# A change to a kernel

A Trainium2 kernel in raw Bass. Each change is traced through the code before it is run; then its result is given, and at the end why.

## The inputs

From the reference program:

~~~python
D_MODEL = 1024
BATCH = 1
SEQ = 512
DEPTH = 1
MEM_LEN = 256
ATT_W = D_MODEL // 2
ATT_HD = 64
ATT_HEADS = ATT_W // ATT_HD
DILATED = ((128, 1), (512, 4), (2048, 16))
BLK = 128
ML_W = D_MODEL // 2
ML_HEADS = 4
ML_HD = ML_W // ML_HEADS
CHUNK = 128
CONV_K = 4
MIX_W = ATT_W + ML_W
SPLITS = [ATT_W, 2 * ATT_W, 3 * ATT_W, 3 * ATT_W + 2 * ML_W, 3 * ATT_W + 3 * ML_W, 3 * ATT_W + 4 * ML_W]
W_IN = 3 * ATT_W + 4 * ML_W + 2 * ML_HEADS
XA_HEADS = 4
XA_HD = D_MODEL // XA_HEADS
D_FF = ((8 * D_MODEL // 3 + 255) // 256) * 256
REL_BUCKETS = 32
REL_MAX_DIST = 2048
ALPHA = (2 * DEPTH) ** 0.25
BETA = (8 * DEPTH) ** -0.25
LN_EPS = 1e-5
NEG = -1e30
kernel_name = 'hymba_dilated_mlstm_macaron_deepnorm'
_drawn_inputs = setup_inputs
def setup_inputs(seed: int = 0) -> dict:
    key = jax.random.key(seed)
    ks = jax.random.split(key, 20)
    f32 = jnp.float32
    nrm = lambda k, shape, scale: jax.random.normal(k, shape, f32) * scale
    return {
        'x': nrm(ks[0], (BATCH, SEQ, D_MODEL), 1.0),
        'mem': nrm(ks[1], (BATCH, MEM_LEN, D_MODEL), 1.0),
        'rel_bias': nrm(ks[2], (REL_BUCKETS, ATT_HEADS), 0.1),
        'ln_g': 1.0 + nrm(ks[3], (DEPTH, 4, D_MODEL), 0.02),
        'ln_b': nrm(ks[4], (DEPTH, 4, D_MODEL), 0.02),
        'ffn_w_gate': nrm(ks[5], (DEPTH, 2, D_MODEL, D_FF), D_MODEL ** -0.5),
        'ffn_w_up': nrm(ks[6], (DEPTH, 2, D_MODEL, D_FF), D_MODEL ** -0.5),
        'ffn_w_down': nrm(ks[7], (DEPTH, 2, D_FF, D_MODEL), BETA * D_FF ** -0.5),
        'w_in': nrm(ks[8], (DEPTH, D_MODEL, W_IN), D_MODEL ** -0.5),
        'conv_w': nrm(ks[9], (DEPTH, CONV_K, 2 * ML_W), CONV_K ** -0.5),
        'conv_b': nrm(ks[10], (DEPTH, 2 * ML_W), 0.02),
        'ig_bias': nrm(ks[11], (DEPTH, ML_HEADS), 0.1),
        'fg_bias': jnp.linspace(3.0, 6.0, ML_HEADS, dtype=f32)[None] + nrm(ks[12], (DEPTH, ML_HEADS), 0.1),
        'ml_norm_g': 1.0 + nrm(ks[13], (DEPTH, ML_W), 0.02),
        'w_out': nrm(ks[14], (DEPTH, MIX_W, D_MODEL), BETA * MIX_W ** -0.5),
        'xq_w': nrm(ks[15], (DEPTH, D_MODEL, D_MODEL), D_MODEL ** -0.5),
        'xkv_w': nrm(ks[16], (DEPTH, D_MODEL, 2 * D_MODEL), D_MODEL ** -0.5),
        'xo_w': nrm(ks[17], (DEPTH, D_MODEL, D_MODEL), BETA * D_MODEL ** -0.5),
    }
def setup_inputs(seed=0):
    import zlib
    import numpy as np
    out = dict(_drawn_inputs(seed))
    spreads = {}
    factors = {'rel_bias': 8.0, 'conv_b': 8.0, 'ig_bias': 8.0, 'ml_norm_g': 8.0}
    for name, (base, spread) in spreads.items():
        noise = np.random.default_rng([zlib.crc32(name.encode()), seed]).standard_normal(out[name].shape)
        drawn = base * np.exp(spread * noise) if base else spread * noise
        out[name] = __import__('jax').numpy.asarray(drawn.astype(out[name].dtype))
    for name, factor in factors.items():
        out[name] = (out[name] * factor).astype(out[name].dtype)
    return out
~~~

## The kernel

This version passes the check below. Parts that the changes do not touch are left out, as marked.

~~~python
import math
from contextlib import ExitStack
import concourse.bass as bass
from concourse import mybir
F32 = mybir.dt.float32
F32R = mybir.dt.float32r
ALU = mybir.AluOpType
ACT = mybir.ActivationFunctionType
AXX = mybir.AxisListType.X
P = 128
LN_EPS = 1e-5
ALPHA = 2 ** 0.25
# ... lines 13 to 19 left out
class Steps:
    def __init__(self, eng, sem):
        self.eng, self.sem, self.base, self.k = eng, sem, 0, 0
# ... lines 23 to 25 left out
    def link(self, ins):
        self.inc(ins)
        self.eng.wait_ge(self.sem, self.base + self.k)
    def enter(self, i, per):
        self.outer = self.base + self.k
        self.base, self.k = self.outer + i * per, 0
    def leave(self, rounds, per):
        assert self.k == per, (self.k, per)
        self.base, self.k = self.outer + rounds * per, 0
def macaron_layer(nc, x, mem, rel_bias, ln_g, ln_b, w_gate, w_up, w_down, w_in, conv_w, conv_b,
                  ig_bias, fg_bias, ml_g, w_out, xq_w, xkv_w, xo_w, onehot, lnm, bias_rows, out):
    S, D = x.shape[1], x.shape[2]
    FF = w_gate.shape[3]
    KT = D // P
    NB = S // P
    MB = mem.shape[1] // P
    FT = FF // P
    AH = rel_bias.shape[1]
    AW = D // 2
    HD = AW // AH
    PAIRS = AH // 2
    MH = ig_bias.shape[1]
    MW = D // 2
    XH = 4
# ... lines 50 to 55 stand in the diff
    assert FT % 3 == 1 and (FT - TAIL) % SPL == 0 and SPL == 2 * RAW
    U_VA = 3 * FT
    U_QK = U_VA + 4
    U_C0 = U_QK + 2 * PAIRS
    U_VM = U_C0 + 2
    U_C1 = U_VM + 4
    U_OM = U_C1 + 2
    U_C2 = U_OM + 4
    U_XK = U_C2 + 4
    U_WO = U_XK + KT
    U_XV = U_WO + KT
    U_XQ = U_XV + KT
    U_XO = U_XQ + KT
    U_F2 = U_XO + KT
    U_END = U_F2 + 3 * FT
    U_FFN = [0, U_F2]
    SPLIT_STEPS = [9, 10, 12, 13]
    DOWN = [(2 * FT, FT, 0), (U_WO, KT, FT), (U_XO, KT, FT + KT), (U_F2 + 2 * FT, FT, FT + 2 * KT)]
    U_CONV = [U_C0, U_C0 + 1, U_C1, U_C1 + 1, U_C2, U_C2 + 1, U_C2 + 2, U_C2 + 3]
# ... lines 75 to 82 left out
    with ctx:
        KB = 1024
        start = -(-nc.sbuf_base // 64) * 64
        size = (nc.sbuf_usable_end - start) // 64 * 64 - 64
        ctx.enter_context(nc.sbuf_tensor("slab", [P, (size + start - nc.sbuf_base) // 4], F32))
        cursor = [start]
        def at(name, shape, offset, dt=F32):
            return nc.alloc_sbuf_tensor_at(name, shape, dt, offset=offset)
        def sb(name, shape, dt=F32):
            n = 4
            for s in shape[1:]:
                n *= s
            t = at(name, shape, cursor[0], dt)
            cursor[0] += -(-n // 32) * 32
            assert cursor[0] <= start + size, "SBUF is full"
            return t
        xn = sb("xn", [P, NB, D])
        whi = [sb(f"whi{s}", [P, D], F32R) for s in range(SPL)]
        wlo = [sb(f"wlo{s}", [P, D], F32R) for s in range(SPL)]
        raw = [sb(f"raw{s}", [P, D]) for s in range(RAW)]
# ... lines 103 to 112 stand in the diff
        nmax = sb("nmax", [P, NA])
        rsum = sb("rsum", [P, NA])
        rinv = sb("rinv", [P, NA])
        acol = sb("acol", [P, NB, MH])
        emin = sb("emin", [P, NB, MH])
        den = sb("den", [P, NB])
        hst = sb("hst", [P, NB, 6])
        hmv = sb("hmv", [P, MH, NB, 2])
        hrs = sb("hrs", [P, MH, NB])
        xsum = sb("xsum", [P, NB, 2])
        nmean = sb("nmean", [P, NB])
        sqsum = sb("sqsum", [P, NB])
        rstd = sb("rstd", [P, NB])
        eps_col = sb("eps_col", [P, 1])
        gb_at = cursor[0]
        gb = at("gb", [P, 2, D], gb_at)
        craw = [at(f"craw{s}", [P, S + CK - 1], gb_at + s * 2080) for s in range(2)]
        cy = [at(f"cy{s}", [P, S], gb_at + 4160 + s * 2048) for s in range(2)]
        cursor[0] += 4160 + 4096
        hs_at = cursor[0]
        hhi = [at(f"hhi{s}", [P, S], hs_at + s * 4 * KB, F32R) for s in range(SPL)]
        hlo = [at(f"hlo{s}", [P, S], hs_at + s * 4 * KB + 2 * KB, F32R) for s in range(SPL)]
# ... lines 135 to 140 stand in the diff
        wb = [at(f"wb{s}", [P, S], hs_at + (8 + 2 * s) * KB) for s in range(2)]
        lg = [at(f"lg{s}", [P, S], hs_at + (18 + 2 * s) * KB) for s in range(3)]
        cursor[0] += 24 * KB
        ar = cursor[0]
        XTF = [0, ar + 121 * KB // 2]
        xth = [at("xth0", [P, KT, S], ar, F32R), at("xth1", [P, KT, S], ar + 32 * KB, F32R),
               at("xth2", [P, KT, S], ar, F32R), at("xth3", [P, KT, S], XTF[1], F32R)]
        xtl = [at("xtl0", [P, KT, S], ar + 16 * KB, F32R), at("xtl1", [P, KT, S], ar + 48 * KB, F32R),
               at("xtl2", [P, KT, S], ar + 16 * KB, F32R), at("xtl3", [P, KT, S], XTF[1] + 16 * KB, F32R)]
        hb = [at("h0", [P, FT * S], ar + 32 * KB), at("h1", [P, FT * S], ar)]
        eg = [[at(f"eg0_{s}", [P, S], ar + (76 + 2 * s) * KB) for s in range(3)],
              [at(f"eg1_{s}", [P, S], ar + (44 + 2 * s) * KB) for s in range(3)]]
        mt = [None, at("mt1", [P, KT * S], ar), at("mt2", [P, KT * S], ar + 32 * KB)]
        r_ig, r_f, r_a, r_e, r_one, r_sum = (at(f"gate_row{s}", [MH, S], ar + (2 + 2 * s) * KB) for s in range(6))
        qk = [at(f"qk{s}", [P, S], ar + (16 + 2 * s) * KB) for s in range(4)]
        om = at("om", [P, NB, MW], ar + 24 * KB)
        pt = [at(f"pt{s}", [P, S], ar + (64 + 2 * s) * KB) for s in range(PTS)]
        ob = [at(f"ob{s}", [P, NB, P], ar + (74 + 2 * s if s < 2 else 52 + 2 * s) * KB) for s in range(MH)]
# ... lines 159 to 164 stand in the diff
        xpt = [at(f"xpt{s}", [P, MB, S], ar + (56 + 4 * s) * KB) for s in range(2)]
        xp = [at(f"xp{s}", [P, MB * P], ar + (64 + s) * KB) for s in range(3)]
        vmem = at("vmem", [P, MB, D], ar + 72 * KB)
        qx = [at(f"qx{s}", [P, S], ar + (80 + 2 * s) * KB) for s in range(4)]
        squares = [at(f"squares{n}", [P, D], ar + (64 if n < 2 else 32) * KB) for n in range(4)]
        centered = [at(f"centered{n}", [P, D], ar + (68 if n < 2 else 36) * KB) for n in range(4)]
        cursor[0] += 185 * KB // 2
        assert cursor[0] <= start + size, (cursor[0], start + size)
        ps = [ctx.enter_context(nc.psum_tensor(f"ps{b}", [P, 512], F32)) for b in range(8)]
        def sem(name):
            return ctx.enter_context(nc.semaphore(name))
        x_in = [sem(f"x_in{b}") for b in range(NB)]
        raw_in = [sem(f"raw_in{s}") for s in range(RAW)]
        wb_in = [sem(f"wb_in{s}") for s in range(2)]
        small_in = sem("small_in")
        mem_in = sem("mem_in")
        gb_in = sem("gb_in")
        scr_out = sem("scr_out")
        row_out = sem("row_out")
        pool_ok = sem("pool_ok")
        pool_step = sem("pool_step")
        hi_done = sem("hi_done")
        lo_done = sem("lo_done")
        unit_used = sem("unit_used")
        hhi_done = sem("hhi_done")
        hlo_done = sem("hlo_done")
        wg_hi_done = sem("wg_hi_done")
        wg_done = sem("wg_done")
        eg_ready = sem("eg_ready")
        h_done = sem("h_done")
        grp_done = sem("grp_done")
        acc_done = sem("acc_done")
        mean_done = sem("mean_done")
        rstd_done = sem("rstd_done")
        ln_done = sem("ln_done")
        out_ready = sem("out_ready")
        xtr_done = sem("xtr_done")
        xhi_done = sem("xhi_done")
        xlo_done = sem("xlo_done")
# ... lines 204 to 212 stand in the diff
        gcol_ready = sem("gcol_ready")
        acol_done = sem("acol_done")
        emin_done = sem("emin_done")
        lg_ready = sem("lg_ready")
        lg_done = sem("lg_done")
        nmax_done = sem("nmax_done")
        p_done = sem("p_done")
        tr_done = sem("tr_done")
        pt_done = sem("pt_done")
        pv_done = sem("pv_done")
        o_done = sem("o_done")
        ot_done = sem("ot_done")
        mt_ev = sem("mt_ev")
        conv_y = sem("conv_y")
        conv_tanh_done = sem("conv_tanh_done")
        conv_out = sem("conv_out")
        om_done = sem("om_done")
        gb_ready = sem("gb_ready")
# ... lines 231 to 253 left out
        v_step = sem("v_step")
        block = ctx.enter_context(nc.Block())
        @block.sync
        def _(sp):
# ... lines 258 to 295 left out
            def rows4(u, c0):
                v = w_in[0, :, c0:c0 + 512].rearrange("(k p) c -> p k c", p=P)
                for t in range(4):
                    load(u + t, v[:, 2 * t:2 * t + 2, :])
            def conv_pair(h):
                load(U_CONV[2 * h], cols(w_in[0], 3 * AW + h * P))
                load(U_CONV[2 * h + 1], cols(w_in[0], 3 * AW + MW + h * P))
            rows4(U_VA, 2 * AW)
            for p in range(PAIRS):
                load(U_QK + 2 * p, cols(w_in[0], p * P))
                load(U_QK + 2 * p + 1, cols(w_in[0], AW + p * P))
            conv_pair(0)
            rows4(U_VM, 3 * AW + 2 * MW)
            conv_pair(1)
            rows4(U_OM, 3 * AW + 3 * MW)
            conv_pair(2)
            conv_pair(3)
            for t in range(KT):
                load(U_XK + t, cols(xkv_w[0], t * P))
            for k in range(KT):
                load(U_WO + k, w_out[0, k * P:(k + 1) * P, :])
            for k in range(KT):
                load(U_XV + k, xkv_w[0, k * P:(k + 1) * P, D:2 * D])
            for t in range(KT):
                load(U_XQ + t, cols(xq_w[0], t * P))
            for k in range(KT):
                load(U_XO + k, xo_w[0, k * P:(k + 1) * P, :])
            ffn(1)
            for b in range(NB):
                for h in range(2):
                    c = slice(h * 512, h * 512 + 512)
                    sp.wait_ge(out_ready, 2 * b + h + 1)
                    sp.dma_start(out[0, b * P:(b + 1) * P, c], xn[:, b, c]).then_inc(row_out, 16)
            sp.wait_ge(row_out, 16 * 2 * NB)
        @block.gpsimd
# ... lines 331 to 336 stand in the diff
            nc.gpsimd.affine_select(out=sel[:, :, :], in_=sel[:, :, :], compare_op=ALU.not_equal, fill=1.0,
                                    base=0, pattern=[[-1, MH], [0, P]], channel_multiplier=1).then_inc(pool_ok, 1)
            pool.dma_start(crow[0:CK * KT, :], conv_w[0].rearrange("j (c p) -> (j c) p", p=P)).then_inc(small_in, 16)
            pool.dma_start(crow[CK * KT:, :], conv_b[0].rearrange("(c p) -> c p", p=P)).then_inc(small_in, 16)
            pool.dma_start(oh_sb[:, :], onehot).then_inc(small_in, 16)
            pool.dma_start(relb[:, :], rel_bias).then_inc(small_in, 16)
            pool.dma_start(lnm_sb[:, :], lnm).then_inc(small_in, 16)
# ... lines 344 to 350 stand in the diff
                pool.dma_start(gb[:, 1, :], ln_b[0, n].partition_broadcast(P)).then_inc(gb_in, 16)
            load_gb(0)
            pool.wait_ge(brow_done, 1)
            pool.dma_start(bias_rows, tb_sb[:, :].unsqueeze(1).to_broadcast([AH, P, DIST])).then_inc(scr_out, 16)
            pool.wait_ge(scr_out, 16)
            pool.wait_ge(unit_used, U_VA)
            for h in range(AH):
                if h >= 2:
                    pool.wait_ge(lg_done, NB * (h - 1))
                src = bass.AP(bias_rows.tensor, h * P * DIST + P - 1, [[DIST - 1, P], [1, S]])
                pool.dma_start(wb[h % 2][:, :], src).then_inc(wb_in[h % 2], 16)
            pool.wait_ge(pv_done, NA)
            pool.dma_start(memn[:, :, :], mem[0].rearrange("(b p) d -> p b d", p=P)).then_inc(mem_in, 16)
            for h in range(MH):
                for j in range(NB):
                    pool.wait_ge(e_done, NB * h + j + 1)
                    blk = ew[j % 2][:, 0:P]
                    nc.gpsimd.affine_select(out=blk, in_=blk, compare_op=ALU.is_ge, fill=0.0, base=0,
# ... lines 369 to 376 left out
        def _(pe):
# ... lines 378 to 380 left out
            def three(dst, lh, ll, rh, rl, start, stop):
                mm(dst, lh, rh, start=start, stop=False)
                mm(dst, lh, rl, start=False, stop=False)
                return mm(dst, ll, rh, start=False, stop=stop)
            def cols_part(u, dst, xh, xl, k0, k1, rows=slice(None), used=True):
                s = u % SPL
                for k in range(k0, k1):
                    last = three(dst, whi[s][:, k * P:(k + 1) * P], wlo[s][:, k * P:(k + 1) * P],
                                 xh[:, k, rows], xl[:, k, rows], k == 0, k == KT - 1)
                if k1 == KT and used:
                    last.then_inc(unit_used, 1)
            def transpose_rows(n, b):
# ... lines 393 to 396 left out
                for k in range(KT):
                    last = nc.tensor.transpose(ps[2 * b + k // 4][:, (k % 4) * P:(k % 4 + 1) * P],
                                               xn[:, b, k * P:(k + 1) * P], ident[:, :])
                last.then_inc(xtr_done, 1)
            def ffn_up(n):
                u0, xh, xl = U_FFN[n], xth[3 * n], xtl[3 * n]
                def tile(f, i=None):
# ... lines 404 to 407 left out
                    cols_part(u0 + 2 * f, ps[bank][:, :], xh, xl, 0, KT)
                    need(u0 + 2 * f + 1, i)
                    cols_part(u0 + 2 * f + 1, ps[bank + 1][:, :], xh, xl, 0, KT)
                for half in range(2):
                    pe.wait_ge(xlo_done, NB * 3 * n + 2 * half + 2)
                    rows = slice(half * 256, half * 256 + 256)
                    for u in range(4):
                        if half == 0:
                            need(u0 + u)
                        cols_part(u0 + u, ps[u][:, rows], xh, xl, 0, KT, rows, half == 1)
# ... lines 418 to 426 left out
            def product(n, k, b, start, stop, halves=(0, 1)):
                u0, nk, h0 = DOWN[n]
                u, s = u0 + k, (h0 + k) % SPL
                for half in halves:
                    c = slice(half * 512, half * 512 + 512)
                    last = three(ps[2 * b + half][:, :], hhi[s][:, b * P:(b + 1) * P],
# ... lines 433 to 472 left out
                            if end:
                                last.then_inc(unit_used, 1)
                        if not end:
                            last.then_inc(acc_done, 1)
                    if n < 3 and b in (1, 2):
                        transpose_rows(n + 1, b - 1)
            def rows_block(u0, b, dst, xh, xl):
                for t in range(4):
                    if b == 0:
                        need(u0 + t)
                    s = (u0 + t) % SPL
                    for kk in range(2):
                        k = 2 * t + kk
                        last = three(dst, xh[:, k, b * P:(b + 1) * P], xl[:, k, b * P:(b + 1) * P],
                                     whi[s][:, kk * 512:(kk + 1) * 512], wlo[s][:, kk * 512:(kk + 1) * 512],
                                     k == 0, k == KT - 1)
                    if b == NB - 1:
                        last.then_inc(unit_used, 1)
# ... lines 491 to 497 stand in the diff
                                    ident[0:CK * KT + KT, 0:CK * KT + KT]).then_inc(brow_ready, 1)
            pe.wait_ge(pool_ok, 2)
            transpose_rows(0, 0)
            transpose_rows(0, 1)
            ffn_up(0)
            down(0, (3, 1, 2, 0), lambda b: pe.wait_ge(*{3: (brow_done, 1), 1: (h_done, FT - 2), 2: (h_done, FT - 1),
                                                         0: (h_done, FT)}[b]))
            xh, xl = xth[1], xtl[1]
            for b in range(NB):
                if b in (1, 2):
                    transpose_rows(1, b + 1)
# ... lines 509 to 530 stand in the diff
                for c in range(NB):
                    nc.tensor.transpose(ps[5][:, c * MH:(c + 1) * MH], r_a[:, c * P:(c + 1) * P], ident[0:MH, 0:MH])
                    last = nc.tensor.transpose(ps[5][:, 16 + c * MH:16 + (c + 1) * MH], r_f[:, c * P:(c + 1) * P],
                                               ident[0:MH, 0:MH])
                last.then_inc(gcol_ready, 1)
            def logits(n):
                h, i = divmod(n, NB)
                p = h // 2
                if n % (2 * NB) == 0:
                    pe.wait_ge(pj_ev, G_QK + 2 * p + 2)
                if n >= 2:
                    pe.wait_ge(lg_done, n - 1)
                rows = slice((h % 2) * HD, (h % 2) * HD + HD)
                mm(ps[n % 2][:, 0:(i + 1) * P], qk[(2 * p) % 4][rows, i * P:(i + 1) * P],
                   qk[(2 * p + 1) % 4][rows, 0:(i + 1) * P], start=True, stop=True).then_inc(lg_ready, 1)
            def transpose_p(n):
                pe.wait_ge(p_done, n + 1)
                if n >= 2:
                    pe.wait_ge(pt_done, n - 1)
                if n >= 11 and n % 8 == 3:
                    pe.wait_ge(mt_ev, (n - 11) // 8 + 1)
                for j in range(n % NB + 1):
                    last = nc.tensor.transpose(ps[2 + n % 2][:, j * P:(j + 1) * P],
                                               lg[n % 3][:, j * P:(j + 1) * P], ident[:, :])
                last.then_inc(tr_done, 1)
            def values(n):
                h, i = divmod(n, NB)
                pe.wait_ge(pt_done, n + 1)
                if n == 1:
                    pe.wait_ge(acol_done, 1)
                    pe.wait_ge(emin_done, 1)
                if n >= 2:
                    pe.wait_ge(o_done, n - 1)
                for j in range(i + 1):
                    last = mm(ps[4 + n % 2][:, 0:HD], pt[n % PTS][:, j * P:(j + 1) * P],
                              va[:, j, h * HD:(h + 1) * HD], start=j == 0, stop=j == i)
                last.then_inc(pv_done, 1)
            def transpose_o(t):
                if t < PAIRS:
                    pe.wait_ge(o_done, 2 * NB * (t + 1))
                    pe.wait_ge(pt_done, min(8 * t + 10, NA))
                else:
                    pe.wait_ge(hn_done, t - PAIRS + 1)
                if t:
                    pe.wait_ge(mt_ev, t)
                o = ob[t % 2 if t < PAIRS else t - PAIRS]
                for i in range(NB):
                    last = nc.tensor.transpose(ps[3][:, i * P:(i + 1) * P], o[:, i, :], ident[:, :])
                last.then_inc(ot_done, 1)
# ... lines 580 to 589 stand in the diff
                if n % 8 == 0:
                    project(*quarter)
                attention(n)
                if n % 8 == 4 and n >= 12:
                    transpose_o((n - 12) // 8)
                if n == 2:
                    gate_columns()
                if n % 8:
                    project(*quarter)
            def rows_group(u0, g, b):
                pe.wait_ge(pj_ev, g + b - 1)
                rows_block(u0, b, ps[6 + (g + b) % 2][:, :], xh, xl)
            for b in range(3):
                attention(NA + b)
                rows_group(U_VM, G_VM, b)
            transpose_o(PAIRS - 1)
            rows_group(U_VM, G_VM, 3)
            def kq(h, j):
                s = NB * h + j
                if j == 0:
                    pe.wait_ge(conv_out, 2 * h + 2)
                if s < 2:
                    pe.wait_ge(lg_done, NA)
# ... lines 613 to 616 left out
            def numerators(h):
                pe.wait_ge(st_done, NB * (h + 1))
                if h == 0:
                    pe.wait_ge(pj_ev, G_VM + NB)
                    pe.wait_ge(pool_ok, 3)
                    pe.wait_ge(o_done, NA)
                else:
                    pe.wait_ge(fin1_done, h)
                for i in range(NB):
                    c = 256 * (i % 2)
                    for j in range(i + 1):
                        slot = (NA + NB * h + j) % PTS
# ... lines 629 to 631 left out
            def spread_g(h):
                if h == 0:
                    pe.wait_ge(pt_done, NA)
# ... lines 635 to 637 left out
            def transpose_mem(b):
# ... lines 639 to 643 left out
                for k in range(KT):
                    last = nc.tensor.transpose(ps[6 + k // 4][:, (k % 4) * P:(k % 4 + 1) * P],
                                               memn[:, b, k * P:(k + 1) * P], ident[:, :])
# ... lines 647 to 702 left out
            for k in range(KT):
# ... lines 704 to 707 left out
                for b in range(MB):
                    for half in range(2):
                        c = slice(half * 512, half * 512 + 512)
                        last = three(ps[2 * b + half][:, :], mth[:, k, b * P:(b + 1) * P],
# ... lines 712 to 723 left out
            for n in range(NX + 4):
                if 2 <= n < NX + 2:
# ... lines 726 to 729 left out
                    for b in range(MB):
                        last = nc.tensor.transpose(ps[2 + m % 2][:, b * P:(b + 1) * P],
                                                   xp[m % 3][:, b * P:(b + 1) * P], ident[:, :])
# ... lines 733 to 773 left out
        def _(act):
            step = Steps(act, a_step)
            def fn(*a, **k):
                return nc.scalar.activation(*a, **k)
            def split(c, i=None):
# ... lines 779 to 783 left out
                fn(whi[c % SPL][:, :], raw[c % RAW][:, :], ACT.Copy).then_inc(hi_done, 1)
            def split_act(n, k, src, i=None):
# ... lines 786 to 788 left out
                fn(hhi[(h0 + k) % SPL][:, :], src, ACT.Copy).then_inc(hhi_done, 1)
            def x_hi(n, b):
                act.wait_ge(xtr_done, NB * n + b + 1)
                for h in range(2):
                    fn(xth[n][:, 4 * h:4 * h + 4, b * P:(b + 1) * P],
                       ps[2 * b + h][:, :].rearrange("p (k c) -> p k c", k=4), ACT.Copy).then_inc(xhi_done, 1)
            def inv_std(n, b):
                act.wait_ge(mean_done, NB * n + b + 1)
                step.link(fn(squares[n][:, :], xn[:, b, :], ACT.Square, bias=nmean[:, b:b + 1],
                             accum_out=sqsum[:, b:b + 1]))
                step.link(fn(rstd[:, b:b + 1], sqsum[:, b:b + 1], ACT.Ln, scale=1.0 / D, bias=eps_col[:, 0:1]))
                fn(rstd[:, b:b + 1], rstd[:, b:b + 1], ACT.Exp, scale=-0.5).then_inc(rstd_done, 1)
            def h_tile(n, k, i=None):
                if i is None:
                    return hb[n][:, k * S:(k + 1) * S]
                return hb[n][:, bass.ds(k * S + i * (SPL * S), S)]
            def split_h(n, k, i=None):
                act.wait_ge(h_done, lin(FT * n + k + 1, SPL, i))
                split_act(3 * n, k, h_tile(n, k, i), i)
            def split_mt(n, k):
                act.wait_ge(mt_ev, KT * (n - 1) + k + 1)
                split_act(n, k, mt[n][:, k * S:(k + 1) * S])
            def ffn_up(n):
                u0 = U_FFN[n]
                act.preload_act_table_set("exp_and_others")
                def tile(f, i=None):
                    split(u0 + 2 * f + AHEAD, i)
                    act.wait_ge(unit_used, lin(u0 + 2 * f + 1, SPL, i))
                    if i is not None or n or f >= 3:
                        act.wait_ge(h_done, lin(FT * n + f - 2, 3, i))
                    fn(eg[n][f % 3][:, :], ps[2 * (f % 3)][:, :], ACT.Tanh, scale=0.5).then_inc(eg_ready, 1)
                    split(u0 + 2 * f + AHEAD + 1, i)
# ... lines 821 to 827 stand in the diff
                        tile(f, i)
                if n == 0:
                    act.wait_ge(scr_out, 16)
                for k in range(3):
                    split_h(n, k)
                tile(FT - 1)
            def ffn_down(n):
                u0 = DOWN[3 * n][0]
                act.preload_act_table_set("natural_log_exp_and_others")
                with act.Fori(0, (FT - TAIL) // SPL) as i:
                    for k in range(SPL):
                        split(u0 + k + AHEAD, i)
                        split_h(n, k + 3, i)
                split_h(n, FT - 1)
                tail(3 * n)
            def mt_down(n):
                split(DOWN[n][0] + AHEAD)
                split(DOWN[n][0] + 1 + AHEAD)
                for k in range(4, KT):
# ... lines 847 to 873 left out
            x_hi(0, 3)
            ffn_up(0)
            ffn_down(0)
            def evacuate(g, dst, ready, value, func=ACT.Copy, scale=1.0, bank=None):
                act.wait_ge(ready, value)
                src = ps[6 + g % 2 if bank is None else bank][:, :]
                if len(dst.shape) == 3:
                    src = src.rearrange("p (h c) -> p h c", h=dst.shape[1])
                fn(dst, src, func, scale=scale).then_inc(pj_ev, 1)
            def va_block(b):
                ready = (grp_done, b + 1) if b < 3 else (unit_used, U_VA + 4)
                evacuate(b, va[:, b, :], *ready, bank=2 * b)
            split(U_VA + 4)
            va_block(0)
            split(U_VA + 5)
            va_block(1)
            x_hi(1, 3)
            va_block(2)
# ... lines 892 to 900 stand in the diff
                if t >= 2:
                    act.wait_ge(conv_out, t - 1)
                evacuate(G_CONV[t], craw[t % 2][:, CK - 1:], unit_used, U_CONV[t] + 1)
            def conv_tanh(t):
                act.wait_ge(conv_y, t + 1)
                fn(craw[t % 2][:, CK - 1:], cy[t % 2][:, :], ACT.Tanh, scale=0.5).then_inc(conv_tanh_done, 1)
            split(U_QK + 4)
            qk_tile(0)
            act.wait_ge(fabs_done, 1)
            step.link(fn(r_e[:, :], r_e[:, :], ACT.Exp, scale=-1.0))
            fn(r_e[:, :], r_e[:, :], ACT.Ln, bias=1.0).then_inc(flog_done, 1)
            split(U_QK + 5)
            qk_tile(1)
            act.preload_act_table_set("exp_and_others")
            def exp_min():
                act.wait_ge(gcol_ready, 1)
                act.wait_ge(acol_done, 1)
                fn(emin[:, :, :], ps[5][:, 16:32].rearrange("p (b c) -> p b c", b=NB), ACT.Exp)\
                    .then_inc(emin_done, 1)
            def probs(n):
                w = (n % NB + 1) * P
                act.wait_ge(nmax_done, n + 1)
                fn(lg[n % 3][:, 0:w], lg[n % 3][:, 0:w], ACT.Exp, bias=nmax[:, n:n + 1],
                   accum_out=rsum[:, n:n + 1]).then_inc(p_done, 1)
            def p_copy(n):
# ... lines 926 to 929 left out
                fn(pt[n % PTS][:, 0:w], ps[2 + n % 2][:, 0:w], ACT.Copy).then_inc(pt_done, 1)
            def mt_copy(t):
                act.wait_ge(ot_done, t + 1)
                fn(mt[1][:, t * S:(t + 1) * S], ps[3][:, :], ACT.Copy).then_inc(mt_ev, 1)
            for n in range(NA):
# ... lines 935 to 951 left out
            p_copy(NA - 2)
# ... lines 953 to 961 left out
            p_copy(NA - 1)
# ... lines 963 to 970 left out
            def weights(h, j):
# ... lines 972 to 978 left out
                fn(ew[j % 2][:, 0:S - j * P], ps[2][:, j * P:S], ACT.Exp, scale=-1.0,
                   bias=acol[:, j, h:h + 1]).then_inc(e_done, 1)
            def head_std(h0, h1):
                act.wait_ge(hvar_done, h1)
                step.link(fn(hrs[:, h0:h1, :], hmv[:, h0:h1, :, 1], ACT.Ln, bias=eps_col[:, 0:1]))
                fn(hrs[:, h0:h1, :], hrs[:, h0:h1, :], ACT.Exp, scale=-0.5).then_inc(hr_done, 1)
            def mem_hi(b):
                act.wait_ge(mtr_done, b + 1)
                for h in range(2):
                    fn(mth[:, 4 * h:4 * h + 4, b * P:(b + 1) * P],
                       ps[6 + h][:, :].rearrange("p (k c) -> p k c", k=4), ACT.Copy).then_inc(mhi_done, 1)
            def key_tile(t):
                act.wait_ge(unit_used, U_XK + t + 1)
                fn(km[:, t, :], ps[6 + t % 2][:, 0:MB * P], ACT.Copy).then_inc(xk_ev, 1)
# ... lines 993 to 1060 left out
            for b in range(MB):
                for h in range(2):
                    fn(vmem[:, b, h * 512:(h + 1) * 512], ps[2 * b + h][:, :], ACT.Copy).then_inc(xv_ev, 1)
            def query(t):
                act.wait_ge(unit_used, U_XQ + t + 1)
                fn(qx[t % 4][:, :], ps[6 + t % 2][:, :], ACT.Copy, scale=XSCALE).then_inc(xq_ev, 1)
# ... lines 1067 to 1070 left out
            for n in range(NX + 5):
                if n % 2 == 0 and 2 <= n <= 12:
                    query(1 + n // 2)
                if 2 <= n < NX + 2:
# ... lines 1075 to 1078 left out
                    fn(xpt[h % 2][:, :, i * P:(i + 1) * P],
                       ps[2 + n % 2][:, 0:MB * P].rearrange("p (b c) -> p b c", b=MB), ACT.Copy).then_inc(xt_ev, 1)
                if n < NX:
# ... lines 1082 to 1084 left out
                    fn(xp[n % 3][:, :], ps[n % 2][:, 0:MB * P], ACT.Exp, bias=nmax[:, n:n + 1],
# ... lines 1086 to 1088 left out
                if n >= 7 and (n - 7) % NB < 2:
# ... lines 1090 to 1092 left out
                    fn(mt[2][:, t * S:(t + 1) * S], ps[4 + c][:, :], ACT.Copy).then_inc(mt_ev, 1)
# ... lines 1094 to 1100 left out
        def _(dve):
# ... lines 1102 to 1121 left out
            def norm(n, b):
                for h in range(2):
# ... lines 1124 to 1128 left out
                    step.inc(v.scalar_tensor_tensor(out=half, in0=half, scalar=ALPHA, in1=ps[2 * b + h][:, :],
                                                    op0=ALU.mult, op1=ALU.add, accum_out=xsum[:, b, h:h + 1]))
                dve.wait_ge(v_step, step.base + step.k)
                v.tensor_scalar(nmean[:, b:b + 1], xsum[:, b, 0:1], xsum[:, b, 1:2], -1.0 / D, ALU.add, ALU.mult)\
# ... lines 1133 to 1135 left out
                step.link(v.scalar_tensor_tensor(out=centered[n][:, :], in0=xn[:, b, :], scalar=nmean[:, b:b + 1],
                                                 in1=gb[:, 0, :], op0=ALU.add, op1=ALU.mult))
                dve.wait_ge(rstd_done, NB * n + b + 1)
                if n < 3:
                    v.scalar_tensor_tensor(out=xn[:, b, :], in0=centered[n][:, :], scalar=rstd[:, b:b + 1],
                                           in1=gb[:, 1, :], op0=ALU.mult, op1=ALU.add).then_inc(ln_done, 1)
                else:
                    for h in range(2):
                        c = slice(h * 512, h * 512 + 512)
                        v.scalar_tensor_tensor(out=xn[:, b, c], in0=centered[n][:, c], scalar=rstd[:, b:b + 1],
                                               in1=gb[:, 1, c], op0=ALU.mult, op1=ALU.add).then_inc(out_ready, 1)
# ... lines 1147 to 1151 left out
            def ffn_up(n):
                u0 = U_FFN[n]
                def tile(f, i=None):
# ... lines 1155 to 1158 left out
                    step.link(v.scalar_tensor_tensor(out=e[:, :], in0=e[:, :], scalar=1.0, in1=ps[bank][:, :],
                                                     op0=ALU.add, op1=ALU.mult))
# ... lines 1161 to 1166 left out
                if n == 0:
                    dve.wait_ge(brow_ready, 1)
                    step.inc(v.tensor_tensor(tb_sb[:, 0:512], ps[6][0:AH, :], lnm_sb[:, 0:512], ALU.add))
                    step.inc(v.tensor_tensor(tb_sb[:, 512:DIST], ps[7][0:AH, 0:DIST - 512], lnm_sb[:, 512:DIST], ALU.add))
# ... lines 1171 to 1173 left out
                    v.tensor_tensor(wg_lo[:, :, :], wg_raw[:, :, :], wg_hi[:, :, :].bitcast(F32), ALU.subtract)\
# ... lines 1175 to 1214 left out
                    x_lo(n + 1, 2)
            step.link(v.memset(eps_col[:, :], LN_EPS))
            x_lo(0, 0)
            split(0)
            x_lo(0, 1)
            split(1)
            split(2)
            split(3)
            x_lo(0, 2)
            x_lo(0, 3)
            ffn_up(0)
            ffn_down(0)
            split(U_VA + 4)
            split(U_VA + 5)
            x_lo(1, 3)
            split(U_VA + 6)
            split(U_VA + 7)
            for s in range(2):
# ... lines 1233 to 1243 stand in the diff
            step.link(v.tensor_tensor_scan(r_sum[:, :], r_one[:, :], r_f[:, :], 0.0, ALU.mult, ALU.add))
            step.link(v.tensor_tensor(r_a[:, :], r_ig[:, :], r_sum[:, :], ALU.subtract))
            step.link(v.tensor_tensor_scan(grow[:, :], r_a[:, :], r_a[:, :], 0.0, ALU.max, ALU.max))
            v.scalar_tensor_tensor(out=r_f[:, :], in0=r_sum[:, :], scalar=-1.0, in1=grow[:, :],
                                   op0=ALU.mult, op1=ALU.subtract).then_inc(rows_done, 1)
            split(U_QK + 5)
            def logits(n):
                h, i = divmod(n, NB)
                w = (i + 1) * P
                dve.wait_ge(lg_ready, n + 1)
                if i == 0:
                    dve.wait_ge(wb_in[h % 2], 16 * (h // 2 + 1))
                if n >= 3:
                    dve.wait_ge(tr_done, n - 2)
                v.scalar_tensor_tensor(out=lg[n % 3][:, 0:w], in0=ps[n % 2][:, 0:w], scalar=HD ** -0.5,
                                       in1=wb[h % 2][:, S - w:S], op0=ALU.mult, op1=ALU.add).then_inc(lg_done, 1)
                dve.wait_ge(lg_done, n + 1)
                v.tensor_reduce(nmax[:, n:n + 1], lg[n % 3][:, 0:w], AXX, ALU.max, negate=True).then_inc(nmax_done, 1)
            def divide(n):
                h, i = divmod(n, NB)
                p = h // 2
                dve.wait_ge(pv_done, n + 1)
                if n % 8 == 0 and p >= 2:
                    dve.wait_ge(ot_done, p - 1)
                step.link(v.reciprocal(rinv[:, n:n + 1], rsum[:, n:n + 1]))
                v.tensor_scalar(ob[p % 2][:, i, (h % 2) * HD:(h % 2 + 1) * HD], ps[4 + n % 2][:, 0:HD],
                                rinv[:, n:n + 1], None, ALU.mult).then_inc(o_done, 1)
            def conv(t):
# ... lines 1272 to 1274 left out
                step.link(v.tensor_scalar(y[:, :], r[:, 0:S], ccol[:, c:c + 1],
                                          ccol[:, CK * KT + c:CK * KT + c + 1], ALU.mult, ALU.add))
                for j in range(1, CK):
                    last = v.scalar_tensor_tensor(out=y[:, :], in0=r[:, j:j + S], scalar=ccol[:, KT * j + c:KT * j + c + 1],
                                                  in1=y[:, :], op0=ALU.mult, op1=ALU.add)
                    if j < CK - 1:
                        step.link(last)
                last.then_inc(conv_y, 1)
            def silu(t):
# ... lines 1284 to 1287 left out
                v.scalar_tensor_tensor(out=qk[t % 4][:, :], in0=e, scalar=1.0, in1=y[:, :],
                                       op0=ALU.add, op1=ALU.mult).then_inc(conv_out, 1)
            for n in range(NA):
                logits(n)
# ... lines 1292 to 1301 left out
            divide(NA - 3)
# ... lines 1303 to 1305 left out
            divide(NA - 2)
            split(U_VM + 5)
            divide(NA - 1)
# ... lines 1309 to 1311 left out
            def sigmoid_om(b):
                dve.wait_ge(pj_ev, G_OM + b + 1)
                v.tensor_scalar(om[:, b, :], om[:, b, :], 1.0, 0.5, ALU.add, ALU.mult).then_inc(om_done, 1)
            def weigh(h, j):
# ... lines 1316 to 1319 left out
                if s < PTS:
                    dve.wait_ge(pv_done, NA + s - PTS + 1)
                else:
                    dve.wait_ge(mpv_done, (s - PTS) // NB + 1)
                v.scalar_tensor_tensor(out=pt[(NA + s) % PTS][:, 0:w], in0=ps[j % 2][:, 0:w], scalar=float(P) ** -0.5 / 4,
                                       in1=ew[j % 2][:, 0:w], op0=ALU.mult, op1=ALU.mult).then_inc(st_done, 1)
            def gated(h):
# ... lines 1327 to 1340 left out
                step.link(v.reciprocal(den[:, :], den[:, :]))
# ... lines 1342 to 1450 left out
            def divide_x(n):
                dve.wait_ge(xe_done, n + 1)
                step.link(v.reciprocal(rinv[:, n:n + 1], rsum[:, n:n + 1]))
# ... lines 1454 to 1484 left out
_INS = ['x', 'mem', 'rel_bias', 'ln_g', 'ln_b', 'ffn_w_gate', 'ffn_w_up', 'ffn_w_down', 'w_in', 'conv_w', 'conv_b',
# ... lines 1486 to 1503 left out
~~~

## The check

Each version is built for the chip and then run in the instruction-level simulator with its race detector on. The run must end, and the outputs must be finite and agree with the reference within bounds. A version can fail by a data race, a semaphore race, a deadlock, NaN or inf, wrong values, a read of memory that it has not written, or a refusal by the build. The simulator fills memory that was never written with NaN and refuses most reads of bytes that still belong to an earlier tile.

## Change 1, to the kernel above

~~~diff
--- before.py
+++ after.py
@@ -50,6 +50,7 @@
     XSCALE = (D // XH) ** -0.5
     CK = conv_w.shape[1]
     DIST = onehot.shape[1]
+    GW = 32 + MH
     NA = AH * NB
     NX = XH * NB
     assert (S, D, MB, MW // MH, KT, HD, CK) == (512, 1024, 2, P, 8, 64, 4)
@@ -103,10 +104,6 @@
         ident = sb("ident", [P, P])
         sel = sb("sel", [MH, MH, P])
         mlg = sb("mlg", [P, MW])
-        gates = sb("gates", [P, NB, 2 * MH])
-        wg_raw = sb("wg_raw", [P, KT, 2 * MH])
-        wg_hi = sb("wg_hi", [P, KT, 2 * MH], F32R)
-        wg_lo = sb("wg_lo", [P, KT, 2 * MH], F32R)
         gbias = sb("gbias", [MH, 2])
         relb = sb("relb", [rel_bias.shape[0], AH])
         ccol = sb("ccol", [P, CK * KT + KT])
@@ -135,6 +132,7 @@
         oh_sb = at("oh_sb", [onehot.shape[0], DIST], hs_at)
         lnm_sb = at("lnm_sb", [AH, DIST], hs_at + 4 * DIST)
         tb_sb = at("tb_sb", [AH, DIST], hs_at + 8 * DIST)
+        wg_raw = at("wg_raw", [P, KT, GW], hs_at + 12 * KB)
         crow = at("crow", [CK * KT + KT, P], hs_at + 12 * DIST)
         va = at("va", [P, NB, AW], hs_at)
         memn = at("memn", [P, MB, D], hs_at)
@@ -159,6 +157,8 @@
         ew = [at(f"ew{s}", [P, S], ar + (78 + 2 * s) * KB) for s in range(2)]
         vx = at("vx", [P, NB, MH, P + 1], ar + 82 * KB)
         grow = at("grow", [MH, S], ar + 82 * KB + NB * MH * (P + 1) * 4)
+        wg_hi = at("wg_hi", [P, KT, GW], ar + 82 * KB + NB * MH * (P + 1) * 4, F32R)
+        wg_lo = at("wg_lo", [P, KT, GW], ar + 82 * KB + NB * MH * (P + 1) * 4 + KT * GW * 4, F32R)
         mth = at("mth", [P, KT, MB * P], ar + 32 * KB, F32R)
         mtl = at("mtl", [P, KT, MB * P], ar + 40 * KB, F32R)
         km = at("km", [P, KT, MB * P], ar + 48 * KB)
@@ -204,9 +204,8 @@
         brow_ready = sem("brow_ready")
         brow_done = sem("brow_done")
         pj_ev = sem("pj_ev")
-        gate_mm = sem("gate_mm")
-        gate_ev = sem("gate_ev")
         grow_ready = sem("grow_ready")
+        f_ready = sem("f_ready")
         fabs_done = sem("fabs_done")
         flog_done = sem("flog_done")
         rows_done = sem("rows_done")
@@ -331,6 +330,7 @@
         def _(pool):
             nc.gpsimd.memset(ident[:, :], 0.0).then_inc(pool_step, 1)
             nc.gpsimd.memset(sel[:, :, :], 0.0).then_inc(pool_step, 1)
+            nc.gpsimd.memset(wg_raw[:, :, :], 0.0).then_inc(pool_step, 1)
             pool.wait_ge(pool_step, 2)
             nc.gpsimd.affine_select(out=ident[:, :], in_=ident[:, :], compare_op=ALU.not_equal, fill=1.0,
                                     base=0, pattern=[[-1, P]], channel_multiplier=1).then_inc(pool_ok, 1)
@@ -344,7 +344,11 @@
             pool.dma_start(gbias[:, 0:1], ig_bias.rearrange("a h -> h a")).then_inc(small_in, 16)
             pool.dma_start(gbias[:, 1:2], fg_bias.rearrange("a h -> h a")).then_inc(small_in, 16)
             pool.dma_start(mlg[:, :], ml_g[0].partition_broadcast(P)).then_inc(small_in, 16)
-            pool.dma_start(wg_raw[:, :, :], w_in[0, :, 3 * AW + 4 * MW:].rearrange("(k p) c -> p k c", p=P)).then_inc(small_in, 16)
+            pool.wait_ge(pool_step, 3)
+            for g in range(2):
+                c = 3 * AW + 4 * MW + g * MH
+                pool.dma_start(wg_raw[:, :, 32 * g:32 * g + MH],
+                               w_in[0, :, c:c + MH].rearrange("(k p) c -> p k c", p=P)).then_inc(small_in, 16)
             nc.gpsimd.memset(vx[:, :, :, :], 1.0).then_inc(pool_ok, 1)
             def load_gb(n):
                 pool.dma_start(gb[:, 0, :], ln_g[0, n].partition_broadcast(P)).then_inc(gb_in, 16)
@@ -491,7 +495,7 @@
                 if b < NB - 1:
                     last.then_inc(grp_done, 1)
             def bias_rows_and_conv_columns():
-                pe.wait_ge(small_in, 16 * 9)
+                pe.wait_ge(small_in, 16 * 10)
                 mm(ps[6][0:AH, :], relb[:, :], oh_sb[:, 0:512], start=True, stop=True)
                 mm(ps[7][0:AH, 0:DIST - 512], relb[:, :], oh_sb[:, 512:DIST], start=True, stop=True)
                 nc.tensor.transpose(ps[7][:, 256:256 + CK * KT + KT], crow[:, :],
@@ -509,22 +513,15 @@
                 pe.wait_ge(xlo_done, NB + b + 1)
                 rows_block(U_VA, b, ps[2 * b][:, :], xh, xl)
             pe.wait_ge(wg_done, 1)
-            for b in range(NB):
-                for k in range(KT):
-                    last = three(ps[1][:, b * 2 * MH:(b + 1) * 2 * MH], xh[:, k, b * P:(b + 1) * P],
-                                 xl[:, k, b * P:(b + 1) * P], wg_hi[:, k, :], wg_lo[:, k, :], k == 0, k == KT - 1)
-            last.then_inc(gate_mm, 1)
+            for k in range(KT):
+                last = three(ps[1][0:GW, :], wg_hi[:, k, :], wg_lo[:, k, :], xh[:, k, :], xl[:, k, :], k == 0, k == KT - 1)
+            last.then_inc(grow_ready, 1)
             def project(u, g, k0=0, k1=KT):
                 if k0 == 0:
                     need(u)
                     pe.wait_ge(pj_ev, g if g == G_QK else g - 1)
                 cols_part(u, ps[6 + g % 2][:, :], xh, xl, k0, k1)
             project(U_QK, G_QK)
-            pe.wait_ge(gate_ev, 1)
-            for b in range(NB):
-                nc.tensor.transpose(ps[3][0:MH, b * P:(b + 1) * P], gates[:, b, 0:MH], ident[:, :])
-                last = nc.tensor.transpose(ps[5][0:MH, b * P:(b + 1) * P], gates[:, b, MH:2 * MH], ident[:, :])
-            last.then_inc(grow_ready, 1)
             project(U_QK + 1, G_QK + 1)
             def gate_columns():
                 pe.wait_ge(rows_done, 1)
@@ -580,10 +577,12 @@
             def attention(n):
                 if 2 <= n < NA + 2:
                     transpose_p(n - 2)
-                if n < NA:
+                if n < NA and n % 8:
                     logits(n)
                 if 3 <= n < NA + 3:
                     values(n - 3)
+                if n < NA and n % 8 == 0:
+                    logits(n)
             for n in range(NA):
                 q = 2 + n // 4
                 quarter = (U_QK + q, G_QK + q, 2 * (n % 4), 2 * (n % 4) + 2)
@@ -821,7 +820,7 @@
                 for f in range(3):
                     tile(f)
                 if n == 0:
-                    act.wait_ge(small_in, 16 * 9)
+                    act.wait_ge(small_in, 16 * 10)
                     fn(wg_hi[:, :, :], wg_raw[:, :, :], ACT.Copy).then_inc(wg_hi_done, 1)
                 with act.Fori(1, FT // 3) as i:
                     for f in range(3):
@@ -892,9 +891,8 @@
             split(U_VA + 6)
             split(U_VA + 7)
             va_block(3)
-            act.wait_ge(gate_mm, 1)
-            fn(gates[:, :, :], ps[1][:, 0:NB * 2 * MH].rearrange("p (b c) -> p b c", b=NB), ACT.Copy)\
-                .then_inc(gate_ev, 1)
+            act.wait_ge(grow_ready, 1)
+            fn(r_f[:, :], ps[1][32:GW, :], ACT.Copy).then_inc(f_ready, 1)
             def qk_tile(t):
                 evacuate(G_QK + t, qk[t % 4][:, :], unit_used, U_QK + t + 1)
             def conv_tile(t):
@@ -1233,11 +1231,11 @@
                 step.link(v.memset(craw[s][:, 0:CK - 1], 0.0))
             step.link(v.memset(r_one[:, :], 1.0))
             split(U_QK + 4)
-            dve.wait_ge(grow_ready, 1)
-            step.link(v.tensor_scalar(r_ig[:, :], ps[3][0:MH, :], gbias[:, 0:1], None, ALU.add))
-            step.link(v.tensor_scalar(r_f[:, :], ps[5][0:MH, :], gbias[:, 1:2], None, ALU.add))
+            dve.wait_ge(f_ready, 1)
+            step.link(v.tensor_scalar(r_f[:, :], r_f[:, :], gbias[:, 1:2], None, ALU.add))
             v.scalar_tensor_tensor(out=r_e[:, :], in0=r_f[:, :], scalar=-1.0, in1=r_f[:, :],
                                    op0=ALU.mult, op1=ALU.max).then_inc(fabs_done, 1)
+            step.link(v.tensor_scalar(r_ig[:, :], ps[1][0:MH, :], gbias[:, 0:1], None, ALU.add))
             dve.wait_ge(flog_done, 1)
             step.link(v.scalar_tensor_tensor(out=r_f[:, :], in0=r_f[:, :], scalar=0.0, in1=r_e[:, :],
                                              op0=ALU.min, op1=ALU.subtract))
~~~

### Trace

1. Hunks in order.
 - Adds `GW = 32 + MH` = 36.
 - Drops `gates` and the private slots of `wg_raw`, `wg_hi`, `wg_lo`.
 - Puts `wg_raw` [128, 8, 36] at `hs_at + 12 * KB`.
 - Puts `wg_hi` and `wg_lo` over and behind `grow`, near the end of the arena.
 - Drops `gate_mm` and `gate_ev`, adds `f_ready`.
 - Pool: third memset on `pool_step`, a wait for 3, two gate DMAs instead of one.
 - PE: `small_in` wait becomes 160. Gates go directly as rows into `ps[1][0:36, :]`, and the transposes into banks 3 and 5 go.
 - PE `attention`: `logits(n)` goes after `values(n - 3)` when n % 8 == 0.
 - ACT: `small_in` wait becomes 160, and `ps[1][32:GW, :]` is copied to `r_f`.
 - DVE: `r_f` bias in place, then `r_e` with `fabs_done`, then `r_ig` from `ps[1][0:MH, :]`.

2. Pool. The memsets of `ident`, `sel` and `wg_raw` raise `pool_step` to 1, 2, 3. Can `wait_ge(pool_step, 2)` be met by the wrong pair? The Trainium skill's GPSIMD page has each core serve instructions in order, and an instruction completes only when all eight cores are done. Value 2 therefore means `ident` and `sel` are finished. `pool.wait_ge(pool_step, 3)` orders the `wg_raw` memset before the DMAs. Later uses of `pool_step`, if any, are in left-out lines.

3. `small_in` increments: conv_w, conv_b, onehot, rel_bias, lnm, gbias twice, mlg, gates twice. That is 10, or 160, and both printed waits say `16 * 10`. Each gate DMA writes 4 columns at 0 or 32, while columns 4 to 31 stay zero from the memset. Every byte of `wg_raw` is written before it is read.

4. `wg_raw` space: 8 * 36 * 4 = 1152 bytes at 12288 to 13440 of the hs region. The ACT loop `split_h(n, k + 3, i)` after three heads, with one more at the end, gives TAIL = 4. The 24 KiB region then fits SPL = 6, so `hhi3` at 12 KiB aliases `wg_raw`. `crow` starts at 12 * DIST; `bias_rows` reads need DIST of about 639 or 640, so it ends by about 8192 and is clear. `wb` ends at 12 KiB. Does `hhi3` overwrite `wg_raw` too early? Its first write is `split_h(0, 3)`, after `h_done` reaches 4. ACT's own read into `wg_hi` raises `wg_hi_done`, and `h_done` covers it if DVE waits for `wg_hi_done` before the fourth tile. The DVE read into `wg_lo` stands in `ffn_up(0)`, and as printed order suggests before the fourth tile's `h_done`; the exact placing is partly in left-out lines. No fault shows.

5. `wg_hi` and `wg_lo` space: `vx` is 4 * 4 * 129 * 4 = 8256 bytes, so `wg_hi` starts at 83968 + 8256 = 92224 and `wg_lo` ends at 92224 + 2304 = 94528. The arena is 94720 bytes, so it fits. During `ffn_up(0)`, `h0` covers 32 to 76 KiB and `eg0` 76 to 82 KiB, so neither touches it. `xth3`/`xtl3` come far later. `grow` overwrites `wg_hi` and part of `wg_lo` in partitions 0 to 3. That DVE scan follows `flog_done`, from ACT after `grow_ready`, from the last PE gate matmul. The reads are finished.

6. The new matmul: stationary [128, 36], moving [128, 512], output `ps[1][0:36, :]`, exactly one bank. `k == 0` starts and `k == KT - 1` stops one group. `xh[:, k, :]` needs all four blocks, and the b = 3 trip has waited for `xlo_done` = NB + 4. The group computes w.T @ x, giving the input gates in rows 0 to 3 and the forget gates in rows 32 to 35. ACT reads partitions 32 to 35 and writes 0 to 3, both at quadrant starts; the held-instruction model in the Vector page treats input and output start quadrants separately, though for ACT the Trainium skill does not say outright. The bias is then applied on partitions 0 to 3, matching `gbias`.

7. `r_f` lies at `ar + 4 * KB`, inside old `xth0`. Its readers on PE, the `ffn_up(0)` matmuls, precede `grow_ready` there, where matmuls complete in order. ACT increments `f_ready`, DVE waits on it, and the in-place bias add is linked before `r_e` reads it. This closes.

8. `attention` reorder, n = 8: `transpose_p(6)`, `values(5)`, `logits(8)`. `values(5)` waits `pt_done` 6 and `o_done` 4. These need `transpose_p(5)`, issued in trip 7, and `divide(3)`. The DVE epilogue begins at `divide(NA - 3)`, which suggests the loop has reached `divide(n - 4)` or further, so `divide(3)` precedes DVE `logits(8)`. No cycle is visible. At n = 0 there are no values, so the trip is unchanged.

9. The removed PE wait on `gate_ev` protected the transposes of `gates`, and those are gone as well. Banks 3 and 5 next receive `transpose_p(1)` and `gate_columns`; their earlier `x_hi(1, ...)` readers lie behind the `xlo_done` waits.

10. Bank 1 now has two readers after the gate group: the ACT copy, and DVE `step.link(v.tensor_scalar(r_ig[:, :], ps[1][0:MH, :], ...))`. ACT's read completes before `f_ready`, so these two do not collide. Which PE instruction next writes bank 1, and does it wait for the DVE read? `project` uses banks 6 and 7. `logits(0)` writes bank 0 and `logits(1)` writes `ps[1][:, 0:256]`, covering partitions 0 to 3.

11. PE waits on the way to `logits(1)`. `project(U_QK + 2, ...)` needs unit U_QK+2, whose DVE split precedes `split(U_QK + 4)` and so the gate rows. `logits(0)` waits `pj_ev` ≥ G_QK + 2. `attention(1)` then takes `if n < NA and n % 8` directly: no `pj_ev` wait, since 1 % 8 is not 0, and no `lg_done` wait, since n < 2. The only candidate is `pj_ev` ≥ G_QK + 2.

12. That value comes from ACT `qk_tile(1)`. Before it ACT executes `wait_ge(fabs_done, 1)`, Exp, Ln with `flog_done`, and `split(U_QK + 5)`. The DVE half of that split is issued after the scans; the printed ACT half writes `whi` from `raw` and has its waits left out. `fabs_done` is incremented by the `r_e` instruction, and the `r_ig` read of bank 1 is issued after that instruction. So `fabs_done` says nothing about the `r_ig` read. Its completion is posted on `v_step`, which no printed PE or ACT line waits on, and `rows_done` is first waited for in `gate_columns` at n == 2, after `logits(1)`.

13. In the old order both PSUM reads preceded `fabs_done`, which carried them to PE. With the read moved behind it, the path DVE `r_ig` read → PE `logits(1)` write is missing. In usual timing ACT's Exp, Ln, split and evacuation give the read time to finish, so values would probably be right. Yet nothing orders the pair, and the PSUM page asks for a guard by bank and quadrant.

14. Weighing: space, counts, zero padding and the aliases close on printed lines. What remains is the unordered pair on bank 1, DVE reading `ps[1][0:4]` and PE writing it in `logits(1)`. The forecast is that the race detector reports this. The doubt is a wait hidden in ACT's `split`, or a detector that only sees overlap in time.

Verdict before the run: it fails with a data race (chance of passing: 27 in 100).

### Result

The version failed with a data race.

~~~text
PsumBankConflict: PSUM bank conflict (core 0): PE WRITE(ps1) and the earlier DVE READ(ps1) both use PSUM bank 1, partitions 0-31, and nothing orders them: the earlier instruction is DVE instruction #188 and engine PE is only synchronized with DVE instructions through #187.
Prior Instruction I-6750 : DVE TensorScalarPtr out=[dt.float32@gate_row0_132_set:[[512, 4], [1, 512]]] in=[dt.float32@ps1_set:[[512, 4], [1, 512]], dt.float32@gbias_68_set:[[2, 4], [1, 1]]] op0=AluOpType.add reverse0=False op1=AluOpType.bypass reverse1=False apply_transpose=False is_tensor_scalar_addr=False is_scalar_tensor_tensor=False is_tensor_tensor_scan=False negate_second_output=False  update:S[v_step]++1
Current Instruction I-1913 :  PE Matmult out=[dt.float32@ps1_set:[[512, 128], [1, 256]]] in=[dt.float32@qk1_139_set:[[512, 64], [1, 256]], dt.float32@qk0_138_set+128:[[512, 64], [1, 128]]] start_tensor_calc=True stop_tensor_calc=True tile_size=(64, 128) tile_position=(0, 0)  update:S[lg_ready]++1
~~~

## Trying a fix

Step 12 found this fault: DVE instruction #188 is the `r_ig` read of `ps1`, #187 the `r_e` instruction raising `fabs_done`, and the PE write is `logits(1)`. Placing the read before `r_e` lets the existing `fabs_done` and `pj_ev` chain cover it, without another wait.

~~~diff
--- before.py
+++ after.py
@@ -1234,7 +1234,7 @@
             dve.wait_ge(f_ready, 1)
             step.link(v.tensor_scalar(r_f[:, :], r_f[:, :], gbias[:, 1:2], None, ALU.add))
+            step.link(v.tensor_scalar(r_ig[:, :], ps[1][0:MH, :], gbias[:, 0:1], None, ALU.add))
             v.scalar_tensor_tensor(out=r_e[:, :], in0=r_f[:, :], scalar=-1.0, in1=r_f[:, :],
                                    op0=ALU.mult, op1=ALU.max).then_inc(fabs_done, 1)
-            step.link(v.tensor_scalar(r_ig[:, :], ps[1][0:MH, :], gbias[:, 0:1], None, ALU.add))
             dve.wait_ge(flog_done, 1)
             step.link(v.scalar_tensor_tensor(out=r_f[:, :], in0=r_f[:, :], scalar=0.0, in1=r_e[:, :],
~~~

The link makes DVE wait for the bank 1 read before it issues `r_e`. `fabs_done` then carries that completion to ACT, and `pj_ev` from `qk_tile(1)` carries it to PE before `logits(1)`. No count, address or semaphore total changes, and ACT's own read already precedes `f_ready`. The remaining risk is a second fault behind this one, in the moved `logits(n)` or the shared gate storage; the printed waits speak against it. Chance of passing: 87 in 100.

The patched version passed the check.

The pass confirms that the existing `fabs_done` and `pj_ev` chain carries the bank 1 read to PE, in the simulator; the patched version was not run on a chip. The patch cures the fault. It gives up one part of the change: `fabs_done`, and so ACT's Exp and Ln, again waits for the `r_ig` instruction. A semaphore on that read, waited for by PE before `logits(1)`, would order the pair without that wait.

## Why change 1 failed

The rule comes from the message and from the Trainium skill's PSUM page: accesses to one bank and quadrant by two engines must be ordered by a semaphore. Before the change, DVE read the gate rows from banks 3 and 5. The gates' reader in bank 1 was ACT's copy to `gates`, and PE's wait on `gate_ev`, as well as ACT's later `pj_ev` increments, covered it.

On a chip an overlap would raise `PSUM_COLLISION` and could corrupt the read. ACT's Exp, Ln and evacuation likely keep the two apart in time, but in the failing version nothing guarantees it (not run).

The trace in hindsight. Steps 10 to 13 decided it and hold. Recounted: `small_in` 10 * 16 = 160, `vx` 8256 bytes, `wg_lo` ending at 94528 of 94720, TAIL 4 and SPL 6.

Step 4 (placing of the `wg_lo` read) and step 8 (`divide` order) rested on left-out lines; the patched version keeps both arrangements and passed, which settles them for the simulator only. Step 14's doubt about a wait hidden in ACT's `split`, or a detector that sees only overlap in time, is settled: neither saved the failing version. The trace named no second fault, and the pass showed none.

To carry over. When a PSUM read moves behind the instruction whose increment other engines wait on, or to a bank that is reused sooner, follow that bank and quadrant to the next writer and check that some wait of the writing engine, at or before the write, covers the read itself, directly or through a chain of other engines.
